# A change to a kernel

A Trainium2 kernel in raw Bass. Each change is traced through the code before it is run; then its result is given, and at the end why.

## The inputs

From the reference program:

~~~python
D_MODEL = 1024
BATCH = 1
SEQ = 512
DEPTH = 1
DEC_BATCH = 1
DEC_SEQ = 1024
PAST_LEN = 128
GRID_W = 64
N_ATTN_HEADS = 8
HEAD_DIM = 64
ATTN_WIDTH = N_ATTN_HEADS * HEAD_DIM
WIN_ROWS_MAX = 8
WIN_COLS = 16
CONV_WIDTH = D_MODEL - ATTN_WIDTH
CONV_GROUPS = 8
CONV_K = 31
IN_COLS = 3 * ATTN_WIDTH + 2 * CONV_WIDTH
N_EXPERTS = 16
EC_FACTOR = 2
D_EXPERT = 2816
N_MOD = 6
EPS = 1e-6
kernel_name = "hymba_na_conformer_ec_encoder"
_drawn_inputs = setup_inputs
def setup_inputs(seed: int = 0) -> dict:
    key = jax.random.key(seed)
    ks = jax.random.split(key, 24)
    f32 = jnp.float32
    nrm = lambda k, shape, s: (jax.random.normal(k, shape, f32) * s).astype(f32)
    return {
        "x_prompt": nrm(ks[0], (BATCH, SEQ, D_MODEL), 1.0),
        "x_sample": nrm(ks[1], (DEC_BATCH, DEC_SEQ, D_MODEL), 1.0),
        "c_prompt": nrm(ks[2], (BATCH, D_MODEL), 1.0),
        "c_sample": nrm(ks[3], (DEC_BATCH, D_MODEL), 1.0),
        "ada_w": nrm(ks[4], (D_MODEL, N_MOD * D_MODEL), 0.5 * D_MODEL ** -0.5),
        "ada_b": nrm(ks[5], (N_MOD * D_MODEL,), 0.01),
        "norm1_g": 1.0 + nrm(ks[6], (D_MODEL,), 0.01),
        "w_in": nrm(ks[7], (D_MODEL, IN_COLS), D_MODEL ** -0.5),
        "q_norm_g": 1.0 + nrm(ks[8], (HEAD_DIM,), 0.01),
        "k_norm_g": 1.0 + nrm(ks[9], (HEAD_DIM,), 0.01),
        "rpb": nrm(ks[10], (N_ATTN_HEADS, 2 * WIN_ROWS_MAX - 1, 2 * WIN_COLS - 1), 0.1),
        "conv_w": nrm(ks[11], (CONV_K, CONV_WIDTH), CONV_K ** -0.5),
        "conv_b": nrm(ks[12], (CONV_WIDTH,), 0.01),
        "conv_ln_g": 1.0 + nrm(ks[13], (CONV_WIDTH,), 0.01),
        "conv_ln_b": nrm(ks[14], (CONV_WIDTH,), 0.01),
        "w_out": nrm(ks[15], (D_MODEL, D_MODEL), D_MODEL ** -0.5),
        "norm2_g": 1.0 + nrm(ks[16], (D_MODEL,), 0.01),
        "w_router": nrm(ks[17], (D_MODEL, N_EXPERTS), D_MODEL ** -0.5),
        "w_gate": nrm(ks[18], (N_EXPERTS, D_MODEL, D_EXPERT), D_MODEL ** -0.5),
        "w_up": nrm(ks[19], (N_EXPERTS, D_MODEL, D_EXPERT), D_MODEL ** -0.5),
        "w_down": nrm(ks[20], (N_EXPERTS, D_EXPERT, D_MODEL), D_EXPERT ** -0.5),
    }
def setup_inputs(seed=0):
    import zlib
    import numpy as np
    out = dict(_drawn_inputs(seed))
    spreads = {}
    factors = {'ada_b': 6.957,
     'norm1_g': 8.0,
     'q_norm_g': 8.0,
     'k_norm_g': 8.0,
     'rpb': 8.0,
     'conv_b': 8.0,
     'conv_ln_g': 8.0,
     'conv_ln_b': 29.766,
     'norm2_g': 8.0}
    for name, (base, spread) in spreads.items():
        noise = np.random.default_rng([zlib.crc32(name.encode()), seed]).standard_normal(out[name].shape)
        drawn = base * np.exp(spread * noise) if base else spread * noise
        out[name] = jnp.asarray(drawn.astype(out[name].dtype))
    for name, factor in factors.items():
        out[name] = (out[name] * factor).astype(out[name].dtype)
    return out
~~~

## The kernel

This version passes the check below. Parts that the changes do not touch are left out, as marked.

~~~python
from contextlib import ExitStack
import numpy as np
import concourse.bass as bass
from concourse import mybir
F32 = mybir.dt.float32
F32R = mybir.dt.float32r
U32 = mybir.dt.uint32
ALU = mybir.AluOpType
ACT = mybir.ActivationFunctionType
AX = mybir.AxisListType
P = 128
D = 1024
KD = D // P
PROMPT, SAMPLE = 512, 1024
TOKENS = PROMPT + SAMPLE
# ... lines 16 to 18 left out
HEADS, DH = 8, 64
WA = HEADS * DH
WC = D - WA
IN_COLS = 3 * WA + 2 * WC
GRID_W, WIN_ROWS, WIN_COLS = 64, 8, 16
# ... lines 24 to 33 left out
Q_COLS, K_COLS = 16, 32
COL_BLOCKS = GRID_W // Q_COLS
KEY_COL0 = [min(max(Q_COLS * j - WIN_COLS // 2, 0), GRID_W - K_COLS) for j in range(COL_BLOCKS)]
ROW_SETS = [(0, 0, 0, 8, 8, 0), (PROMPT, 0, 0, 12, 16, 256), (PROMPT, 8, 4, 12, 16, 640)]
PATTERN = [0, 1, 1, 2]
BIAS_COLS = 1024
BLOCKS = [(s, j) for s in range(3) for j in range(COL_BLOCKS)]
V_ROWS = [(0, 0), (0, 4), (PROMPT, 0), (PROMPT, 4), (PROMPT, 8), (PROMPT, 12)]
def group(tile):
    return 0 if tile * P < PROMPT else 1
def program(nc, A, outs):
    g = ExitStack()
    sems = {}
    def sem(name):
        if name not in sems:
            sems[name] = g.enter_context(nc.semaphore(name))
        return sems[name]
# ... lines 51 to 55 left out
    v_d = dram("v_d", [TOKENS, WA])
    xhat_d = dram("xhat_d", [TOKENS, D])
    y_d = [outs[0].rearrange("b l d -> (b l) d"), outs[1].rearrange("b l d -> (b l) d")]
    x_d = [A["x_prompt"].rearrange("b l d -> (b l) d"), A["x_sample"].rearrange("b l d -> (b l) d")]
# ... lines 60 to 66 left out
    with g:
        ident = sb(g, "ident", [P, P])
# ... lines 69 to 72 left out
        qkg = sb(g, "qkg", [P, 2])
# ... lines 74 to 76 left out
        front(nc, A, sem, sb, ps, ada_d, rows_of, x_d, qk_d, conv_d, v_d,
              ident, ones64, eps_col, vecs, convp, qkg, modv, a1, a2)
        affT = sb(g, "affT", [48, SAMPLE])
        o_ctx = ExitStack()
        with o_ctx:
            attn = sb(o_ctx, "attn", [P, 4, TOKENS])
            attend(nc, A, sem, sb, ps, qk_d, v_d, ident, attn)
            mix(nc, A, sem, sb, ps, rows_of, x_d, y_d, ada_d, conv_d, xhat_d, ident, eps_col, modv, a2, affT, attn)
        experts(nc, A, sem, sb, ps, y_d, ada_d, xhat_d, ident, modv, a2, affT)
# ... lines 86 to 105 left out
def front(nc, A, sem, sb, ps, ada_d, rows_of, x_d, qk_d, conv_d, v_d,
          ident, ones64, eps_col, vecs, convp, qkg, modv, a1, a2):
    XR, WR, AR = 3, 3, 3
    CG = 4
    GC = D // CG
# ... lines 111 to 115 left out
    consts, c_loaded, const_set, cs_ready = sem("consts_loaded"), sem("c_loaded"), sem("const_set"), sem("cs_ready")
    qkg_ready = sem("qkg_ready")
# ... lines 118 to 147 left out
    with ExitStack() as c:
# ... lines 149 to 156 left out
        cs = sb(c, "cs", [P, KD, P // CG])
# ... lines 158 to 165 left out
        def view(at, *dims):
            size = 1
            for d in dims:
                size *= d
            flat_view = shared[:, at:at + size]
            if len(dims) == 1:
                return flat_view
            if len(dims) == 2:
                return flat_view.rearrange("p (a b) -> p a b", b=dims[1])
            return flat_view.rearrange("p (a b c) -> p a b c", b=dims[1], c=dims[2])
        aw = [view(i * 4 * D, 4, D) for i in range(AR)]
        xt = view(AR * 4 * D, XR, D)
        xn = view((AR * 4 + XR) * D, 2, D)
        sqz, zg = view(0, 2, TOKENS), view(2 * TOKENS, 2, TOKENS)
        rr, lnr = view(4 * TOKENS, TOKENS), view(5 * TOKENS, TOKENS)
        at = 6 * TOKENS
        u1, acc1, sg, u0, acc0 = (view(at, UW), view(at + UW, AW), view(at + UW + AW, TOKENS),
                                  view(at + UW + AW + TOKENS, UW), view(at + 2 * UW + AW + TOKENS, AW))
        u, acc = (u0, u1), (acc0, acc1)
        U_P, U_S = 0, PROMPT + 2 * PAD
        A_P, A_S = 0, PROMPT + 2 * PAD
        aw_v = A["ada_w"].rearrange("(p k) n -> p k n", k=KD)
# ... lines 188 to 194 stand in the diff
            return psS[:, m % 2, 256:512].rearrange("p (b g r) -> p g b r", g=CG, r=P // CG)[:, :, :, grp]
        def by_k(ap):
            return ap.rearrange("p (g b) -> p g b", b=2)
        def load_w(sp, ct):
            if ct >= WR:
                sp.wait_ge(w_lo_ready, ct - WR + 1)
            kind, j = Z_TILES[ct]
            col = Z_COL0[kind] + j * P
            sp.dma_start(w_raw[:, ct % WR], w_v[:, :, col:col + P]).then_inc(w_loaded[ct % WR], 16)
        def split_hi(act, ct):
            act.wait_ge(w_loaded[ct % WR], 16 * (ct // WR + 1))
            if ct >= 2:
                act.wait_ge(z_done, ct - 1)
            act.activation(w_hi[:, ct % 2], w_raw[:, ct % WR], ACT.Copy).then_inc(w_hi_ready, 1)
        def split_lo(dve, ct):
            dve.wait_ge(w_hi_ready, ct + 1)
            dve.tensor_tensor(w_lo[:, ct % 2], w_raw[:, ct % WR], w_hi[:, ct % 2].bitcast(F32),
                              ALU.subtract).then_inc(w_lo_ready, 1)
        def chunk(n):
            return slice(n * 512, (n + 1) * 512)
        def parts(store):
            return 2 if store[1] == "conv" else 1
        def conv_cols(n):
            at = A_P if n == 0 else A_S + (n - 1) * 512
            return slice(at, at + 512)
        def by_block(ap):
            return ap.rearrange("p (r j c) -> p j r c", j=COL_BLOCKS, c=Q_COLS)
        with nc.Block() as block:
            @block.sync
            def _(sp):
                def load_x(t):
                    if t >= XR:
                        sp.wait_ge(xn_ready, t - XR + 1)
                    sp.dma_start(xt[:, t % XR, :], rows_of(x_d, t)).then_inc(x_loaded[t % XR], 16)
                def load_aw(i):
                    if i >= AR:
                        sp.wait_ge(ada_half, i - AR + 1)
                    m, half = divmod(i, 2)
                    sp.dma_start(aw[i % AR], aw_v[:, 4 * half:4 * half + 4, m * D:(m + 1) * D]).then_inc(aw_loaded[i % AR], 16)
                def store_gate(m, order):
                    sp.wait_ge(ada_row, order)
                    for g in range(CG):
                        sp.dma_start(ada_v[m, g], ada_sb[32 * g:32 * g + 2, m % 2, :]).then_inc(ada_stored, 16)
# ... lines 238 to 243 stand in the diff
                load_x(3)
                load_aw(1)
                load_x(4)
                load_x(5)
                load_aw(2)
                load_x(6)
                load_x(7)
                load_x(8)
                load_aw(3)
                load_x(9)
                load_x(10)
                load_x(11)
                for ct in range(WR):
                    load_w(sp, ct)
                load_aw(4)
                load_aw(5)
                load_w(sp, 3)
                load_aw(6)
                load_aw(7)
                load_w(sp, 4)
# ... lines 264 to 270 left out
                for s in range(NZ + 3):
# ... lines 272 to 274 left out
                    while n < len(stores) and stores[n][0] == s:
# ... lines 276 to 280 left out
                        elif what == "v":
                            sp.wait_ge(v_out, NCH * (Z_TILES[i][1] + 1))
                            sp.dma_start(v_d.rearrange("(t p) c -> p t c", p=P)[:, :, Z_TILES[i][1] * P:(Z_TILES[i][1] + 1) * P],
# ... lines 284 to 292 left out
                sp.wait_ge(ada_stored, 16 * CG * 2)
                for i in range(3):
                    sp.wait_ge(stored[i], 16 * sum(parts(stores[n]) for n in range(i, len(stores), 3)))
            def wait_store(eng, what, i):
                n = store_no[(what, i)]
                eng.wait_ge(stored[n % 3], 16 * sum(parts(stores[m]) for m in range(n % 3, n + 1, 3)))
            def wait_row(eng, s):
                was = [i for i in range(s % 2, s, 2) if Z_TILES[i][0] in "qkv"]
                if was:
                    wait_store(eng, "v" if Z_TILES[was[-1]][0] == "v" else "qk", was[-1])
            @block.tensor
            def _(pe):
                done = [0]
                def turn_x(t):
# ... lines 307 to 309 left out
                    for k in range(KD):
                        mm = pe.transpose(psZ[:, 2 * (t % 3) + k // 4, (k % 4) * P:(k % 4 + 1) * P],
                                          xn[:, t % 2, k * P:(k + 1) * P], ident[:, :])
                    mm.then_inc(xT_done, 1)
                def ada(i):
# ... lines 315 to 321 left out
                    for k in range(4):
                        for g in range(CG):
                            mm = pe.matmul(psS[32 * g:32 * g + 32, m % 2, 0:GC], cs[:, 4 * half + k, :],
                                           aw[i % AR][:, k, g * GC:(g + 1) * GC], start=(half == 0 and k == 0),
                                           stop=(half == 1 and k == 3))
                    mm.then_inc(ada_half, 1)
                def turn_mod(m):
                    pe.wait_ge(ada_row, m + 1)
                    for b in range(2):
                        mm = pe.transpose(psS[:, m % 2, 256 + b * P:256 + (b + 1) * P], ada_sb[:, m % 2, b * P:(b + 1) * P], ident[:, :])
                    mm.then_inc(ada_turned, 1)
                def z_part(s, n, k):
                    bank = psZ[:, 3 * (s % 2) + n, :]
                    pe.matmul(bank, w_hi[:, s % 2, k, :], h_hi[:, k, chunk(n)], start=(k == 0), stop=False)
                    pe.matmul(bank, w_hi[:, s % 2, k, :], h_lo[:, k, chunk(n)], start=False, stop=False)
                    return pe.matmul(bank, w_lo[:, s % 2, k, :], h_hi[:, k, chunk(n)], start=False, stop=(k == KD - 1))
                def side(job):
                    i = index[job]
                    if i >= 2:
                        was, wj, wn = flat[i - 2][1]
                        if was in ("var", "ss"):
                            pe.wait_ge(side_act, sum(s_act[:i - 1]))
                        elif was == "mean":
                            pe.wait_ge(ln_cent, NCH * wj + wn + 1)
# ... lines 346 to 351 stand in the diff
                    bank = psS[:, i % 2, :]
                    if kind == "mean":
                        pe.wait_ge(conv_taps, CONV_K * (j + 1))
                        mm = pe.matmul(bank, ones64[:, :], acc[j % 2][:, conv_cols(n)], start=True, stop=True)
                    elif kind == "var":
                        pe.wait_ge(ln_sq, NCH * j + n + 1)
                        mm = pe.matmul(bank, ones64[:, :], lnr[:, chunk(n)], start=True, stop=True)
                    elif kind == "ss":
                        pe.wait_ge(z_act, sum(acts[:j + 1]))
                        mm = pe.matmul(bank, ones64[:, :], sqz[:, j % 2, chunk(n)], start=True, stop=True)
                    else:
                        pe.wait_ge(z_act, sum(acts[:j + 1]))
                        for b in range(4):
                            mm = pe.transpose(bank[:, b * P:(b + 1) * P],
                                              sqz[:, j % 2, (4 * n + b) * P:(4 * n + b + 1) * P], ident[:, :])
# ... lines 367 to 373 stand in the diff
                pe.wait_ge(cs_ready, 1)
                ada(0)
                turn_x(3)
                ada(1)
                turn_x(4)
                turn_x(5)
                turn_mod(0)
                ada(2)
                turn_x(6)
                turn_x(7)
                turn_x(8)
                ada(3)
                turn_x(9)
                turn_mod(1)
                turn_x(10)
                turn_x(11)
                pe.wait_ge(xT_out, TILES)
                pe.wait_ge(w_lo_ready, 2)
                for k in range(KD - 2):
                    pe.wait_ge(h_lo_ready, k + 1)
# ... lines 394 to 406 left out
                for s in range(2, NZ + 3):
                    todo = list(jobs[s])
                    per = -(-len(todo) // NCH)
                    for n in range(NCH):
                        if s < NZ:
                            if n == 0:
                                pe.wait_ge(w_lo_ready, s + 1)
                                if acts[s - 2]:
                                    pe.wait_ge(z_act, sum(acts[:s - 1]))
                                if dves[s - 2]:
                                    pe.wait_ge(z_dve, sum(dves[:s - 1]))
                            for k in range(KD):
                                mm = z_part(s, n, k)
                            if n == NCH - 1:
                                mm.then_inc(z_done, 1)
                        if s == 2 and n == 0:
                            turn_mod(3)
                            ada(8)
                        elif s == 2 and n == 1:
                            ada(9)
                        elif s == 2 and n == 2:
                            ada(10)
                        elif s == 3 and n == 0:
                            turn_mod(4)
                            ada(11)
                        for job in todo[per * n:per * (n + 1)]:
# ... lines 433 to 446 stand in the diff
                    if t < TILES:
                        act.wait_ge(x_loaded[t % XR], 16 * (t // XR + 1))
                        if t >= 2:
                            act.wait_ge(xT_done, t - 1)
                        act.activation(xn[:, t % 2, :], xt[:, t % XR, :], ACT.Square,
                                       accum_out=st[:, 0, t:t + 1]).then_inc(sq_done, 1)
                        act.wait_ge(ms_done, t + 1)
                        act.activation(st[:, 2, t:t + 1], st[:, 1, t:t + 1], ACT.Sqrt).then_inc(rt_done, 1)
                    if 1 <= t <= TILES:
                        u_ = t - 1
                        act.wait_ge(xT_done, u_ + 1)
                        act.activation(xhT[:, :, u_ * P:(u_ + 1) * P],
                                       psZ[:, 2 * (u_ % 3):2 * (u_ % 3) + 2, :].rearrange("p a b -> p (a b)").rearrange("p (k q) -> p k q", q=P),
                                       ACT.Copy).then_inc(xT_out, 1)
                split_hi(act, 0)
                split_hi(act, 1)
                act.wait_ge(mod_ready, MOD_COUNT[1])
                act.wait_ge(xT_out, TILES)
                for k in range(KD):
                    for grp, cols in ((0, slice(0, PROMPT)), (1, slice(PROMPT, TOKENS))):
                        m = act.activation(h_hi[:, k, cols], xhT[:, k, cols], ACT.Identity,
                                           bias=modv[:, grp, 0, k:k + 1], scale=a1[:, grp, k:k + 1])
                    m.then_inc(h_hi_ready, 1)
                for s in range(NZ + 3):
                    if 1 <= s and s + 1 < NZ:
                        split_hi(act, s + 1)
                    for job in jobs[s]:
# ... lines 474 to 479 left out
                        if kind in ("var", "ss"):
                            act.wait_ge(side_done, i + 1)
                            row = lnr if kind == "var" else rr
                            act.activation(row[:, chunk(n)], psS[:, i % 2, :], ACT.Ln, bias=eps_col[:, :]).then_inc(side_act, 1)
# ... lines 484 to 501 left out
                    for j in range(4):
                        if s == CONV_DONE[j] + 2:
                            act.wait_ge(ln_norm, NCH * (j + 1))
                            act.activation(acc[j % 2], acc[j % 2], ACT.Silu, bias=convp[:, j, CONV_K + 2:CONV_K + 3],
                                           scale=convp[:, j, CONV_K + 1:CONV_K + 2]).then_inc(ln_out, 1)
                    if s < NZ:
# ... lines 508 to 515 left out
                        elif kind in "qk":
                            act.activation(sqz[:, s % 2, :], prods, ACT.Square)
                            wait_row(act, s)
                            if kind == "q":
                                act.wait_ge(qkg_ready, 1)
                                for n in range(NCH):
                                    m = act.activation(zg[:, s % 2, chunk(n)].rearrange("p (j r c) -> p j r c", j=COL_BLOCKS, c=Q_COLS),
                                                       by_block(psZ[:, 3 * (s % 2) + n, :]), ACT.Identity, scale=qkg[:, 0:1])
                                m.then_inc(z_act, 1)
                            else:
                                act.activation(zg[:, s % 2, :], prods, ACT.Identity, scale=qkg[:, 1:2]).then_inc(z_act, 1)
# ... lines 527 to 529 left out
            def _(pool):
# ... lines 531 to 533 left out
                for at in (U_P, U_P + PAD + PROMPT, U_S, U_S + PAD + SAMPLE):
                    m = pool.memset(u0[:, at:at + PAD], 0.0)
                m.then_inc(pads_set, 1)
                pool.wait_ge(ada_half, HALVES)
                for at in (U_P, U_P + PAD + PROMPT, U_S, U_S + PAD + SAMPLE):
                    m = pool.memset(u1[:, at:at + PAD], 0.0)
                m.then_inc(pads_set, 1)
            def tap(dve, j, t):
                src, dst = u[j % 2][:, t:t + AW], acc[j % 2]
                if t == 0:
                    dve.tensor_scalar(dst, src, convp[:, j, 0:1], convp[:, j, CONV_K:CONV_K + 1],
                                      ALU.mult, ALU.add).then_inc(conv_taps, 1)
                else:
                    dve.wait_ge(conv_taps, CONV_K * j + t)
                    dve.scalar_tensor_tensor(out=dst, in0=src, scalar=convp[:, j, t:t + 1], in1=dst,
                                             op0=ALU.mult, op1=ALU.add).then_inc(conv_taps, 1)
            @block.vector
            def _(dve):
                taps = 0
                def ada_rows(m):
                    dve.wait_ge(ada_half, 2 * m + 2)
                    if m >= 2:
                        if m - 2 in GATES:
                            dve.wait_ge(ada_stored, 16 * CG)
                        else:
                            dve.wait_ge(ada_turned, MOD_TURN[m - 2])
                    dve.tensor_tensor(ada_sb[:, m % 2, :], rows_at(m), ada_b2[:, m, :], ALU.add).then_inc(ada_row, 1)
                def mod(m):
                    dve.wait_ge(ada_turned, MOD_TURN[m])
                    for grp in range(2):
                        if m in (0, 3):
                            dve.tensor_copy(by_k(modv[:, grp, 0 if m == 0 else 2, :]), turned_at(m, grp)).then_inc(mod_ready, 1)
                        else:
# ... lines 567 to 574 stand in the diff
                    dve.wait_ge(rt_done, t + 1)
                    dve.reciprocal(st[:, 3, t:t + 1], st[:, 2, t:t + 1]).then_inc(r_done, 1)
# ... lines 577 to 582 stand in the diff
                    elif t == 9:
                        ada_rows(1)
                mod(1)
                split_lo(dve, 0)
                split_lo(dve, 1)
                for k in range(KD):
                    dve.wait_ge(h_hi_ready, k + 1)
                    for grp, cols in ((0, slice(0, PROMPT)), (1, slice(PROMPT, TOKENS))):
                        m = dve.tensor_scalar(xhT[:, k, cols], xhT[:, k, cols], a1[:, grp, k:k + 1], modv[:, grp, 0, k:k + 1],
                                              ALU.mult, ALU.add)
                    m.then_inc(hm_ready, 1)
                    dve.wait_ge(hm_ready, k + 1)
                    dve.tensor_tensor(h_lo[:, k, :], xhT[:, k, :], h_hi[:, k, :].bitcast(F32), ALU.subtract).then_inc(h_lo_ready, 1)
                ada_rows(2)
                for s in range(1, NZ + 3):
                    if s + 1 < NZ:
                        split_lo(dve, s + 1)
                    if s == 2:
                        ada_rows(3)
                    for part in range(NCH):
                        for _ in range(TAPS_PART[part]):
# ... lines 604 to 627 left out
                    for job in jobs[s]:
                        kind, j, n = job
                        if kind == "var":
                            dve.wait_ge(ln_r, NCH * j + n + 1)
                            dve.tensor_tensor(acc[j % 2][:, conv_cols(n)], acc[j % 2][:, conv_cols(n)], lnr[:, chunk(n)],
                                              ALU.mult).then_inc(ln_norm, 1)
                        elif kind == "ss":
                            before = sum(1 for k, _ in Z_TILES[:j] if k in "qk")
                            dve.wait_ge(qk_r, NCH * before + n + 1)
                            out, r = zg[:, j % 2, chunk(n)], rr[:, chunk(n)]
                            if Z_TILES[j][0] == "q":
                                out, r = out.rearrange("p (j r c) -> p j r c", j=COL_BLOCKS, c=Q_COLS), by_block(r)
                            dve.tensor_tensor(out, out, r, ALU.mult).then_inc(qk_out, 1)
                    if s < NZ:
                        kind, j = Z_TILES[s]
                        if kind == "value":
                            dve.wait_ge(z_done, s + 1)
                            dve.wait_ge(z_act, sum(acts[:s + 1]))
                            dve.wait_ge(pads_set, min(j + 1, 2))
                            if j >= 2:
                                dve.wait_ge(conv_taps, CONV_K * (j - 1))
                            p0 = psZ[:, 3 * (s % 2), :]
                            p1 = psZ[:, 3 * (s % 2) + 1:3 * (s % 2) + 3, :].rearrange("p a b -> p (a b)")
                            dve.tensor_tensor(u[j % 2][:, U_P + PAD:U_P + PAD + PROMPT], p0, sg[:, 0:PROMPT], ALU.mult)
                            dve.tensor_tensor(u[j % 2][:, U_S + PAD:U_S + PAD + SAMPLE], p1, sg[:, PROMPT:TOKENS],
                                              ALU.mult).then_inc(z_dve, 1)
def attend(nc, A, sem, sb, ps, qk_d, v_d, ident, attn):
    NB = len(BLOCKS)
    UNITS = HEADS * NB
# ... lines 657 to 663 stand in the diff
    pT_done, pT_out, o_done, r_ready, o_out = sem("pT_done"), sem("pT_out"), sem("o_done"), sem("r_ready"), sem("o_out")
    with ExitStack() as c:
        qk = sb(c, "qk", [P, 8, TOKENS])
        v = sb(c, "v", [P, len(V_ROWS) * COL_BLOCKS, WA])
        bias = sb(c, "bias", [P, 4, 3, BIAS_COLS])
        sc = sb(c, "sc", [P, 2, 384])
        pr = sb(c, "pr", [P, PR, 384])
        pT = sb(c, "pT", [P, 2, 3, 2, P])
        nm = sb(c, "nm", [P, 4])
        sm = sb(c, "sm", [P, 4])
        rs = sb(c, "rs", [P, 4])
        psS = ps(c, "psSc", [P, 4, 512])
        psT = ps(c, "psPT", [P, 2, 512])
        psO = ps(c, "psOh", [P, 2, 512])
        def unit(i):
# ... lines 679 to 710 stand in the diff
                    h, b, s, j = unit(i)
                    t0, qr, kr, rows, _, _ = ROW_SETS[s]
                    if b == 0 and h % 2 == 0:
                        pe.wait_ge(qk_loaded[h // 2], 32)
                    if i >= 4:
                        pe.wait_ge(s_biased, i - 3)
                    lo = DH * (h % 2)
                    at = t0 + qr * GRID_W + j * P
                    q = qk[lo:lo + DH, h // 2, at:at + P]
                    k = qk[lo:lo + DH, 4 + h // 2, t0 + kr * GRID_W:t0 + (kr + rows) * GRID_W].rearrange(
                        "p (r c) -> p r c", c=GRID_W)[:, :, KEY_COL0[j]:KEY_COL0[j] + K_COLS]
                    pe.matmul(psS[:, i % 4, 0:rows * K_COLS], q, k, start=True, stop=True).then_inc(s_done, 1)
                def turn(i):
                    pe.wait_ge(p_scaled, i + 1)
                    if i >= 2:
                        pe.wait_ge(pT_out, i // 2)
                    for m in range(ROW_SETS[unit(i)[2]][3] // 4):
                        mm = pe.transpose(psT[:, i % 2, m * P:(m + 1) * P], pr[:, i % PR, m * P:(m + 1) * P], ident[:, :])
                    mm.then_inc(pT_done, 1)
                def pv(u):
                    h, b, s, j = unit(2 * u)
# ... lines 732 to 740 stand in the diff
                        for w in range(2):
                            mm = pe.matmul(psO[w * DH:(w + 1) * DH, u % 2, 0:P],
                                           v[:, (first + m) * COL_BLOCKS + j, (h + w) * DH:(h + w + 1) * DH], pT[:, u % 2, m, w, :],
                                           start=(m == 0), stop=(m == rows // 4 - 1))
                    mm.then_inc(o_done, 1)
                for u in range(PAIRS + 3):
                    if u < PAIRS:
                        scores(2 * u)
                        scores(2 * u + 1)
                    if u >= 3:
                        pv(u - 3)
                    if 2 <= u < PAIRS + 2:
                        turn(2 * u - 4)
                        turn(2 * u - 3)
            @block.vector
            def _(dve):
                for u in range(PAIRS + 4):
                    if u < PAIRS:
# ... lines 759 to 767 stand in the diff
                                dve.wait_ge(p_ready, i - 1)
                            dve.tensor_tensor_reduce(out=sc[:, i % 2, 0:w], in0=psS[:, i % 4, 0:w],
                                                     in1=bias[:, (h + i % 2) % 4, PATTERN[j], at:at + w], scale=-1.0, scalar=3e38,
                                                     op0=ALU.add, op1=ALU.min, accum_out=nm[:, i % 4:i % 4 + 1]).then_inc(s_biased, 1)
                    if 1 <= u < PAIRS + 1:
                        e = 2 * (u - 1)
                        w = ROW_SETS[unit(e)[2]][3] * K_COLS
                        dve.wait_ge(p_ready, e + 2)
                        dve.reciprocal(rs[:, e % 4:e % 4 + 2], sm[:, e % 4:e % 4 + 2]).then_inc(r_ready, 1)
                        dve.wait_ge(r_ready, u)
                        for i in (e, e + 1):
                            dve.tensor_scalar(pr[:, i % PR, 0:w], pr[:, i % PR, 0:w], rs[:, i % 4:i % 4 + 1], None,
                                              ALU.mult).then_inc(p_scaled, 1)
                    if u >= 4:
                        o = u - 4
                        h, b, s, j = unit(2 * o)
                        t0, qr = ROW_SETS[s][:2]
                        dve.wait_ge(o_done, o + 1)
                        out = attn[:, h // 2, t0 + qr * GRID_W:t0 + (qr + 8) * GRID_W].rearrange(
                            "p (r c) -> p r c", c=GRID_W)[:, :, j * Q_COLS:(j + 1) * Q_COLS]
# ... lines 788 to 795 stand in the diff
                        for i in (2 * u, 2 * u + 1):
                            act.wait_ge(s_biased, i + 1)
                            if i >= PR:
                                act.wait_ge(pT_done, i - PR + 1)
                            if i >= 4:
                                act.wait_ge(r_ready, (i - 4) // 2 + 1)
                            act.activation(pr[:, i % PR, 0:w], sc[:, i % 2, 0:w], ACT.Exp, bias=nm[:, i % 4:i % 4 + 1], scale=-1.0,
                                           accum_out=sm[:, i % 4:i % 4 + 1]).then_inc(p_ready, 1)
                    if u >= 2:
                        o = u - 2
                        n = ROW_SETS[unit(2 * o)[2]][3] // 4
                        act.wait_ge(pT_done, 2 * o + 2)
                        if o >= 2:
                            act.wait_ge(o_done, o - 1)
                        act.activation(pT[:, o % 2, 0:n, :, :].rearrange("p m w q -> p w m q"),
                                       psT[:, :, 0:n * P].rearrange("p w (m q) -> p w m q", q=P), ACT.Copy).then_inc(pT_out, 1)
def mix(nc, A, sem, sb, ps, rows_of, x_d, y_d, ada_d, conv_d, xhat_d, ident, eps_col, modv, a2, affT, attn):
    XR = 3
    conv_loaded = [sem(f"conv_loaded{i}") for i in range(NCH)]
    gate_loaded = sem("gate1_loaded")
    w_loaded = [sem(f"w_out_loaded{i}") for i in range(KD)]
# ... lines 817 to 826 left out
    with ExitStack() as c:
# ... lines 828 to 844 left out
        with nc.Block() as block:
            @block.sync
            def _(sp):
# ... lines 848 to 851 left out
                for k in range(KD):
                    sp.dma_start(w_raw[:, k, :], A["w_out"][k * P:(k + 1) * P, :]).then_inc(w_loaded[k], 16)
                for grp in range(2):
                    sp.dma_start(gate1[:, grp, :], ada_d[grp:grp + 1, 2 * D:3 * D].to_broadcast([P, D])).then_inc(gate_loaded, 16)
                sp.dma_start(wr[:, :, :], A["w_router"].rearrange("(k p) n -> p k n", k=KD)).then_inc(wr_loaded, 16)
# ... lines 857 to 881 left out
            def _(pe):
                for s in range(TILES + 3):
# ... lines 884 to 896 left out
                    if 1 <= s < TILES + 1:
# ... lines 898 to 901 left out
                        for k in range(KD):
                            mm = pe.transpose(psT[:, k // 4, (k % 4) * P:(k % 4 + 1) * P], xh[:, t % 2, k * P:(k + 1) * P], ident[:, :])
# ... lines 904 to 912 left out
                    if s >= 3:
# ... lines 914 to 917 left out
                        pe.transpose(psL[0:48, 1, 0:P], af[:, t % 2, :], ident[:, :]).then_inc(aff_t, 1)
            @block.scalar
            def _(act):
# ... lines 921 to 931 left out
                for s in range(TILES + 2):
                    if s + 1 < TILES:
                        split(s + 1)
                    if 1 <= s < TILES + 1:
# ... lines 936 to 944 left out
                        for k in range(KD):
                            m = act.activation(h2[:, t % 2, k, :], psT[:, k // 4, (k % 4) * P:(k % 4 + 1) * P], ACT.Identity,
                                               bias=modv[:, group(t), 2, k:k + 1], scale=a2[:, group(t), k:k + 1])
                        m.then_inc(h2_ready, 1)
                    if s >= 2:
# ... lines 950 to 953 left out
                        act.activation(ex[:, t % 2, :], psL[:, 0, 0:EXPERTS], ACT.Exp, bias=lg[:, 1, t % 2:t % 2 + 1],
                                       accum_out=lg[:, 2, t % 2:t % 2 + 1]).then_inc(l_exp, 1)
            @block.vector
            def _(dve):
# ... lines 958 to 970 left out
                for s in range(TILES + 3):
                    if s + 1 < TILES:
                        split(s + 1)
                    if 1 <= s < TILES + 1:
# ... lines 975 to 979 left out
                        dve.tensor_tensor(tg, psO[:, 2 * (t % 2):2 * (t % 2) + 2, :].rearrange("p a b -> p (a b)"),
                                          gate1[:, group(t), :], ALU.mult).then_inc(gated, 1)
# ... lines 982 to 984 left out
                        dve.tensor_scalar(st[:, 1, t:t + 1], st[:, 0, t:t + 1], 1.0 / D, EPS, ALU.mult, ALU.add).then_inc(ms_done, 1)
# ... lines 986 to 991 left out
                        dve.tensor_scalar(xh[:, t % 2, :], xt[:, t % XR, :], st[:, 3, t:t + 1], None, ALU.mult).then_inc(xh_ready, 1)
                    if 2 <= s < TILES + 2:
# ... lines 994 to 997 left out
                        dve.tensor_scalar(lg[:, 1, t % 2:t % 2 + 1], lg[:, 0, t % 2:t % 2 + 1], -1.0, None, ALU.mult).then_inc(l_neg, 1)
# ... lines 999 to 1001 left out
                        at = 32 * group(t)
# ... lines 1003 to 1006 left out
                        dve.tensor_scalar(af[:, t % 2, at:at + EXPERTS], ex[:, t % 2, :], lg[:, 3, t % 2:t % 2 + 1], None,
                                          ALU.mult).then_inc(aff_ready, 1)
# ... lines 1009 to 1015 left out
def experts(nc, A, sem, sb, ps, y_d, ada_d, xhat_d, ident, modv, a2, affT):
# ... lines 1017 to 1039 left out
    with ExitStack() as c:
# ... lines 1041 to 1070 left out
        w_gu = A["w_gu"]
        w_dn = A["w_down"].rearrange("e (c t p) d -> e c p t d", c=CHUNKS, t=2)
        with nc.Block() as block:
            @block.sync
            def _(sp):
                for grp in range(2):
                    sp.dma_start(gate2[:, grp, :], ada_d[grp:grp + 1, 5 * D:6 * D].to_broadcast([P, D])).then_inc(gate_loaded, 16)
                def load_gu(e, ci, first):
                    back = last_user(ci, RING_GU, CHUNKS)
                    if not (first and back < 0):
# ... lines 1081 to 1083 left out
                def load_dn(e, ci, first):
                    back = last_user(ci, RING_DN, CHUNKS)
                    if not (first and back < 0):
# ... lines 1087 to 1089 left out
                def loads(e, first):
                    for ci in range(CHUNKS):
                        load_gu(e, ci, first)
                        if ci >= 1:
                            load_dn(e, ci - 1, first)
                    load_dn(e, CHUNKS - 1, first)
# ... lines 1096 to 1099 left out
            def _(pe):
                pe.wait_ge(top_v, ROUNDS)
                pe.transpose(psG[:, 0, 0:48], vals[:, :], ident[0:48, 0:48]).then_inc(tT_done, 1)
                pe.wait_ge(idx_f, 1)
                pe.transpose(psG[:, 1, 0:48], idxf[:, :], ident[0:48, 0:48]).then_inc(tT_done, 1)
                def turn(k, bank):
                    pe.transpose(psG[:, bank, 2 * CAP:2 * CAP + P], xg_s[:, k * P:(k + 1) * P], ident[:, :])
                    pe.transpose(psG[:, bank + 1, 2 * CAP:2 * CAP + P], xg_p[:, k * P:(k + 1) * P],
                                 ident[:, :]).then_inc(x_turned, 1)
# ... lines 1109 to 1116 left out
                def gate_up(e, i, first, last):
# ... lines 1118 to 1121 left out
                    if not (first and i < 2):
                        pe.wait_ge(gu_sum, n - 1)
                    if turned_in(i) is not None and not last:
# ... lines 1125 to 1140 left out
                def down(e, i, first):
# ... lines 1142 to 1144 left out
                    if i == 0 and not first:
                        pe.wait_ge(y_scaled, 3 * e)
                    st, en = i == 0, i == FT - 1
                    s_hi, pp, s_lo = (hs[:, i % HS, at * P:(at + 1) * P] for at in range(3))
# ... lines 1149 to 1156 left out
                def expert(e, first, last):
                    for i in range(FT - 2):
                        gate_up(e, i, first, last)
                        if i >= BEHIND:
                            down(e, i - BEHIND, first)
                    gate_up(e, FT - 2, first, last)
                    gate_up(e, FT - 1, first, last)
                    for i in range(FT - 2 - BEHIND, FT):
                        down(e, i, first)
# ... lines 1166 to 1168 left out
            def _(pool):
# ... lines 1170 to 1194 left out
                def expert(e, last):
# ... lines 1196 to 1199 left out
                    if not last:
# ... lines 1201 to 1205 left out
                    if not last:
# ... lines 1207 to 1211 left out
            def splits(e, i, last):
                if i + AHEAD < FT:
                    return e, i + AHEAD
                return None if last else (e + 1, i + AHEAD - FT)
            @block.scalar
            def _(act):
                def stage(k, bank):
                    for grp, b, cols in ((1, bank, slice(0, P)), (0, bank + 1, slice(P, CAP))):
                        m = act.activation(xst[:, k, cols], psG[:, b, 2 * CAP:2 * CAP + cols.stop - cols.start], ACT.Identity,
                                           bias=modv[:, grp, 2, k:k + 1], scale=a2[:, grp, k:k + 1])
# ... lines 1222 to 1229 left out
                def hi_down(e, i, first):
# ... lines 1231 to 1236 left out
                    if not (first and back < 0):
# ... lines 1238 to 1246 left out
                def step(e, i, first, last):
                    a = i % 2
                    n = e * FT + i
                    nxt = splits(e, i, last)
                    act.wait_ge(gu_done, n + 1)
                    if turned_in(i) is not None and not last:
# ... lines 1253 to 1262 left out
                    if i == FT - 1:
                        hi_down(e, i, first)
                    back = last_user(i, HS, FT)
                    if not (first and back < 0):
# ... lines 1267 to 1269 left out
                    if i < FT - 1:
                        hi_down(e, i, first)
# ... lines 1272 to 1274 left out
                def expert(e, first, last):
                    for i in range(FT):
                        if i == 0 and not first:
                            yhalf(e - 1)
                        step(e, i, first, last)
# ... lines 1280 to 1292 left out
            def _(dve):
# ... lines 1294 to 1318 left out
                def y_out(e):
# ... lines 1320 to 1324 left out
                    dve.scalar_tensor_tensor(out=ye[:, :], in0=psY[:, 0:2, :].rearrange("p a b -> p (a b)"), scalar=gnow[:, 1:2],
                                             in1=gate2[:, 1, :], op0=ALU.mult, op1=ALU.mult)
# ... lines 1327 to 1329 left out
                    dve.scalar_tensor_tensor(out=yp[:, :], in0=yp[:, :], scalar=gnow[0:CAP_P, 0:1],
                                             in1=gate2[0:CAP_P, 0, :], op0=ALU.mult, op1=ALU.mult).then_inc(y_scaled, 1)
                def step(e, i, first, last):
                    a = i % 2
                    n = e * FT + i
                    nxt = splits(e, i, last)
                    dve.wait_ge(gu_low, n + 1)
                    if not (first and i < 2):
# ... lines 1338 to 1345 left out
                    dve.tensor_tensor(hid[:, a, :], sl[:, a, :], gu[:, a, 1, :], ALU.mult).then_inc(hid_done, 1)
# ... lines 1347 to 1357 left out
                def expert(e, first, last):
                    for i in range(FT):
                        if i == 0 and not first:
                            y_out(e - 1)
                        step(e, i, first, last)
# ... lines 1363 to 1374 left out
def bias_layout(rpb):
    padded = np.concatenate([rpb.reshape(HEADS, -1), np.full((HEADS, 1), NEG, rpb.dtype)], axis=1)
    off = rpb.shape[1] * rpb.shape[2]
    where = np.full((P, 3, BIAS_COLS), off, np.int64)
    for t0, qr0, kr0, rows, grid_rows, at in ROW_SETS:
        for j in (0, 1, 3):
            for q in range(P):
                r, cq = qr0 + q // Q_COLS, j * Q_COLS + q % Q_COLS
                rs = min(max(r - WIN_ROWS // 2, 0), grid_rows - WIN_ROWS)
                cs = min(max(cq - WIN_COLS // 2, 0), GRID_W - WIN_COLS)
                for kr in range(rs, rs + WIN_ROWS):
                    a = (kr - r + WIN_ROWS - 1) * (2 * WIN_COLS - 1) + (cs - cq + WIN_COLS - 1)
                    b = at + (kr - kr0) * K_COLS + cs - KEY_COL0[j]
                    where[q, PATTERN[j], b:b + WIN_COLS] = np.arange(a, a + WIN_COLS)
    return np.ascontiguousarray(padded[:, where])
def lay_out(inputs):
# ... lines 1391 to 1395 left out
    a["ident"] = np.eye(P, dtype=np.float32)
    a["ones64"] = np.kron(np.eye(P // DH), np.full((DH, DH), 1.0 / DH)).astype(np.float32)
    a["qk_gain"] = np.stack([np.tile(np.asarray(inputs[n]), P // DH) for n in ("q_norm_g", "k_norm_g")], axis=1)
# ... lines 1399 to 1401 left out
    a["bias"] = bias_layout(np.asarray(inputs["rpb"]))
# ... lines 1403 to 1421 left out
~~~

## The check

Each version is built for the chip and then run in the instruction-level simulator with its race detector on. The run must end, and the outputs must be finite and agree with the reference within bounds. A version can fail by a data race, a semaphore race, a deadlock, NaN or inf, wrong values, a read of memory that it has not written, or a refusal by the build. The simulator fills memory that was never written with NaN and refuses most reads of bytes that still belong to an earlier tile.

## Change 1, to the kernel above

~~~diff
--- before.py
+++ after.py
@@ -188,7 +188,7 @@
         b_v = A["ada_b"].rearrange("(m g n) -> g m n", g=CG, n=GC)
         ada_v = ada_d.rearrange("r (m g n) -> m g r n", g=CG, n=GC)
         w_v = A["w_in"].rearrange("(k p) n -> p k n", k=KD)
-        CONSTS = 16 * (5 + CG)
+        CONSTS = 16 * (4 + CG)
         def rows_at(m):
             return psS[:, m % 2, 0:GC]
         def turned_at(m, grp):
@@ -238,6 +238,7 @@
                 for i, name in enumerate(("c_prompt", "c_sample")):
                     sp.dma_start(cT[:, i, :], A[name].rearrange("b (p k) -> (b p) k", k=KD)).then_inc(c_loaded, 16)
                 load_x(0)
+                sp.dma_start(ident[:, :], A["ident"]).then_inc(c_loaded, 16)
                 load_x(1)
                 load_x(2)
                 load_aw(0)
@@ -346,6 +347,7 @@
                         else:
                             pe.wait_ge(v_out, NCH * Z_TILES[wj][1] + wn + 1)
                     else:
+                        pe.wait_ge(consts, CONSTS)
                         pe.wait_ge(ada_row, MODS)
                         pe.wait_ge(mod_ready, MOD_COUNT[4])
                     kind, j, n = job
@@ -367,7 +369,7 @@
                     mm.then_inc(side_done, 1)
                     assert i == done[0]
                     done[0] += 1
-                pe.wait_ge(consts, CONSTS)
+                pe.wait_ge(c_loaded, 48)
                 turn_x(0)
                 turn_x(1)
                 turn_x(2)
@@ -433,14 +435,13 @@
                             side(job)
             @block.scalar
             def _(act):
-                act.dma_start(ident[:, :], A["ident"]).then_inc(consts, 16)
                 act.dma_start(vecs[:, 0:2 * KD], A["norm_gains"]).then_inc(consts, 16)
                 for g in range(CG):
                     act.dma_start(ada_b2[32 * g:32 * g + 32], b_v[g:g + 1].to_broadcast([32, MODS, GC])).then_inc(consts, 16)
                 act.dma_start(ones64[:, :], A["ones64"]).then_inc(consts, 16)
                 act.dma_start(convp[:, :, :], A["conv_pack"]).then_inc(consts, 16)
                 act.dma_start(qkg[:, :], A["qk_gain"]).then_inc(consts, 16)
-                act.wait_ge(c_loaded, 32)
+                act.wait_ge(c_loaded, 48)
                 act.wait_ge(const_set, 2)
                 act.activation(cs[:, :, 0:2].rearrange("p k r -> p r k"), cT[:, :, :], ACT.Silu).then_inc(cs_ready, 1)
                 for t in range(TILES + 3):
@@ -567,8 +568,6 @@
                             out, gain = (a1, vecs[:, 0:KD]) if m == 1 else (a2, vecs[:, KD:2 * KD])
                             dve.scalar_tensor_tensor(out=by_k(out[:, grp, :]), in0=turned_at(m, grp), scalar=1.0, in1=by_k(gain),
                                                      op0=ALU.add, op1=ALU.mult).then_inc(mod_ready, 1)
-                dve.wait_ge(consts, CONSTS)
-                dve.tensor_scalar(qkg[:, 0:1], qkg[:, 0:1], DH ** -0.5, None, ALU.mult).then_inc(qkg_ready, 1)
                 for t in range(TILES):
                     dve.wait_ge(sq_done, t + 1)
                     dve.tensor_scalar(st[:, 1, t:t + 1], st[:, 0, t:t + 1], 1.0 / D, EPS, ALU.mult, ALU.add).then_inc(ms_done, 1)
@@ -577,6 +576,8 @@
                     dve.wait_ge(r_done, t + 1)
                     dve.tensor_scalar(xn[:, t % 2, :], xt[:, t % XR, :], st[:, 3, t:t + 1], None, ALU.mult).then_inc(xn_ready, 1)
                     if t == 5:
+                        dve.wait_ge(consts, CONSTS)
+                        dve.tensor_scalar(qkg[:, 0:1], qkg[:, 0:1], DH ** -0.5, None, ALU.mult).then_inc(qkg_ready, 1)
                         ada_rows(0)
                     elif t == 8:
                         mod(0)
@@ -657,7 +658,7 @@
     PAIRS = UNITS // 2
     PR = 6
     qk_loaded = [sem(f"qk_loaded{i}") for i in range(4)]
-    v_loaded = [sem(f"v_loaded{i}") for i in range(len(V_ROWS))]
+    v_loaded = [sem(f"v_loaded{i}") for i in range(COL_BLOCKS)]
     bias_loaded = [sem(f"bias_loaded{i}") for i in range(4)]
     s_done, s_biased, p_ready, p_scaled = (
         sem("s_done"), sem("s_biased"), sem("p_ready"), sem("p_scaled"))
@@ -679,32 +680,31 @@
             u, w = divmod(i, 2)
             t, b = divmod(u, NB)
             return 2 * t + w, b, *BLOCKS[b]
-        def load_v(eng, n):
-            t0, r0 = V_ROWS[n]
-            for j in range(COL_BLOCKS):
-                for r in range(4):
-                    at = t0 + (r0 + r) * GRID_W + KEY_COL0[j]
-                    eng.dma_start(v[r * K_COLS:(r + 1) * K_COLS, n * COL_BLOCKS + j, :],
-                                  v_d[at:at + K_COLS, :]).then_inc(v_loaded[n], 16)
+        v_rows = v_d.rearrange("(n r c) d -> r c n d", r=4, c=GRID_W)
+        def load_v(eng, j):
+            for r in range(4):
+                eng.dma_start(v[r * K_COLS:(r + 1) * K_COLS, :, :].rearrange("p (n j) d -> p n j d", j=COL_BLOCKS)[:, :, j, :],
+                              v_rows[r, KEY_COL0[j]:KEY_COL0[j] + K_COLS]).then_inc(v_loaded[j], 16)
         with nc.Block() as block:
             @block.sync
             def _(sp):
                 def heads(t):
                     for w in range(2):
                         sp.dma_start(qk[:, 4 * w + t, :], qk_d[4 * w + t]).then_inc(qk_loaded[t], 16)
-                def biases(h):
-                    if h >= 4:
+                def biases(h, first, last):
+                    if h >= 4 and first == 0:
                         sp.wait_ge(s_biased, 2 * NB * (h // 2 - 1))
-                    sp.dma_start(bias[:, h % 4], A["bias"][h]).then_inc(bias_loaded[h % 4], 16)
+                    sp.dma_start(bias[:, h % 4, :, first:last], A["bias"][h][:, :, first:last]).then_inc(bias_loaded[h % 4], 16)
                 heads(0)
-                biases(0)
-                biases(1)
-                for n in range(2, len(V_ROWS)):
-                    load_v(sp, n)
+                for h in range(2):
+                    biases(h, 0, 256)
+                for h in range(2):
+                    biases(h, 256, BIAS_COLS)
                 for t in range(1, 4):
                     heads(t)
-                for h in range(2, HEADS):
-                    biases(h)
+                    for h in (2 * t, 2 * t + 1):
+                        biases(h, 0, 256)
+                        biases(h, 256, BIAS_COLS)
             @block.tensor
             def _(pe):
                 def scores(i):
@@ -732,9 +732,8 @@
                     t0, qr, kr, rows, _, _ = ROW_SETS[s]
                     first = V_ROWS.index((t0, kr))
                     pe.wait_ge(pT_out, u + 1)
-                    if h == 0 and j == 0:
-                        for m in range(rows // 4):
-                            pe.wait_ge(v_loaded[first + m], 16 * 4 * COL_BLOCKS)
+                    if u < COL_BLOCKS:
+                        pe.wait_ge(v_loaded[j], 16 * 4)
                     if u >= 2:
                         pe.wait_ge(o_out, u - 1)
                     for m in range(rows // 4):
@@ -759,9 +758,9 @@
                         h, b, s, j = unit(2 * u)
                         w = ROW_SETS[s][3] * K_COLS
                         at = ROW_SETS[s][5]
-                        if b == 0:
-                            dve.wait_ge(bias_loaded[h % 4], 16 * (h // 4 + 1))
-                            dve.wait_ge(bias_loaded[(h + 1) % 4], 16 * (h // 4 + 1))
+                        if j == 0 and s <= 1:
+                            for a in (h, h + 1):
+                                dve.wait_ge(bias_loaded[a % 4], 16 * (2 * (a // 4) + s + 1))
                         for i in (2 * u, 2 * u + 1):
                             dve.wait_ge(s_done, i + 1)
                             if i >= 2:
@@ -788,8 +787,8 @@
                         dve.tensor_copy(out, psO[:, o % 2, 0:P].rearrange("p (r c) -> p r c", c=Q_COLS)).then_inc(o_out, 1)
             @block.scalar
             def _(act):
-                load_v(act, 0)
-                load_v(act, 1)
+                for j in range(COL_BLOCKS):
+                    load_v(act, j)
                 for u in range(PAIRS + 2):
                     if u < PAIRS:
                         w = ROW_SETS[unit(2 * u)[2]][3] * K_COLS
~~~

### Trace

1. Hunks in order.
- `CONSTS` goes from `16 * (5 + CG)` = 144 to `16 * (4 + CG)` = 128.
- SP loads `ident` after `load_x(0)`, incrementing `c_loaded`.
- PE `side`, branch `i < 2`: gains a wait on `consts`.
- PE start: waits on `c_loaded` 48 instead of `consts`.
- ACT: drops its `ident` load and waits on `c_loaded` 48.
- DVE: the `consts` wait and the `qkg` scaling move to t == 5.
- attend: `v_loaded` has 4 semaphores, indexed by j; `load_v` takes j and issues four DMAs.
- attend SP: each head's bias load is split into columns 0:256 and 256:1024, both on `bias_loaded[h % 4]`; `heads(t)` is interleaved.
- PE `pv`: the v wait is for u < 4.
- DVE: the bias wait is at j == 0, s <= 1, with a new formula.
- ACT: issues all `load_v`.

2. Constants. The remaining `consts` increments are `vecs` 1, `ada_b2` 4, `ones64` 1, `convp` 1 and `qkg` 1: 8 DMAs, 128. `c_loaded` gets `c_prompt`, `c_sample` and `ident`: 48. Both printed waits ask for the whole total, so no subset of the DMAs can meet them. Any use in left-out lines cannot be read.

3. Does PE read a constant too early? `turn_x(0)` reads `ident`, covered by `pe.wait_ge(c_loaded, 48)`. `turn_mod` reads `ident` too. `ones64` is read only in `side`, and job i = 0 takes the else branch containing `pe.wait_ge(consts, CONSTS)`. Later jobs follow it on PE. The order of reads holds.

4. DVE at t = 0..4 uses immediates `1.0 / D` and `EPS`, plus `st`, `xt` and `xn`: no constant. At t = 5 the wait precedes `ada_rows(0)`, the first reader of `ada_b2`; `vecs` is first read in `mod(1)`. Can this stall? The constant DMAs stand at the top of ACT with no wait before them, so no cycle arises. ACT reads `qkg[:, 0:1]` after `qkg_ready`. It reads `qkg[:, 1:2]` after `mod_ready` at `MOD_COUNT[1]`, whose DVE increments follow the `consts` wait. `convp` on ACT in the printed Silu comes after `ln_norm`, also downstream of DVE.

5. V addresses. `v_rows` gives token = 256n + 64r + c, n = 0..5. The old address was t0 + (r0 + r) * 64 + KEY_COL0[j], and t0 + 64 * r0 over `V_ROWS` is 0, 256, 512, 768, 1024, 1280 = 256n. These agree. The source is [32, 6, 512]; the destination, after selecting j, is [32, 6, 512] with slots 4n + j. Partitions come from dim 0, r * 32 to r * 32 + 32, so later steps stay within a partition. Four r values fill all 128 partitions.

6. V waits. For u = 0..3, `unit(2 * u)` gives t = 0, b = u, so s = 0 and j = u. Each waits `v_loaded[j]` at 64, the total of that semaphore's four DMAs. After u = 3 all n and all j are loaded, so u = 4 (s = 1, j = 0) and later need nothing. The full total makes the sharing of one semaphore harmless here. The sources in `v_d` were drained by `sp.wait_ge(stored[i], ...)` at the end of the earlier block.

7. SP progress in attend. The sequence is heads(0), bias 0 and 1 first parts, then their second parts, heads(1), bias 2 and 3, heads(2). Bias 4 then waits `s_biased` 2 * 12 * 1 = 24, which needs units 0..23 only: heads pair 0, bias slots 0 and 1, all issued. After bias 5 comes heads(3), then bias 6 waits 48, needing units 24..47, whose inputs `heads(1)` and bias 2, 3 are issued. There is no cycle. Slot reuse: head 4 overwrites slot 0 after unit 23 is biased, and its second part follows on SP behind the same wait. Ordered.

8. Bias columns. s = 0 reads at 0, w = 8 * 32 = 256; s = 1 reads 256:640; s = 2 reads 640:1024. The split at 256 matches the reads. The s = 1 wait for a = 0 is 16 * (0 + 1 + 1) = 32, both DMAs complete, which also covers s = 2.

9. Is the s = 0 wait sound? For u = 0 it is `bias_loaded[0]` >= 16 * (0 + 0 + 1) = 16. Before it can pass, SP has possibly issued
- `biases(0, 0, 256)`: +16 on `bias_loaded[0]`,
- `biases(1, 0, 256)`: +16 on `bias_loaded[1]`,
- `biases(0, 256, BIAS_COLS)`: +16 on `bias_loaded[0]`.

The `if h >= 4 and first == 0` guard means that no SP wait lies between the first and third. Both DMAs for head 0 are in flight on one semaphore. The Trainium skill's DMA page says that each SDMA engine posts its own +1, that completion is not FIFO per issuing engine, and that two in-flight DMAs sharing a semaphore can let a wait for the first pass early. Here, with a 128-partition outer dim, each uses 16 engines: 12 increments from the first and 4 from the second make 16 while four engines' shares of columns 0:256 are still missing. Being issued on one SP queue is no closure.

10. The same holds later. For a = 2, `biases(2, 0, 256)` and `biases(2, 256, BIAS_COLS)` are adjacent on SP, and the wait is 16. For a = 4, slot 0 stands at 32 once head 0 is finished; both parts are issued after the 24-wait, and the wait is 16 * (2 + 0 + 1) = 48 of a final 64. Every s = 0 bias wait has an intermediate threshold that increments of either part can meet. The consumer, `tensor_tensor_reduce` with `in1=bias[..., at:at + w]`, would read columns whose DMA is not proven landed.

11. The other intermediate waits printed differ. `x_loaded[t % XR]` has its next load held by `xn_ready`, `aw_loaded` by `ada_half`, and `w_loaded` by `w_lo_ready`. The old bias loads had one DMA per slot between consumptions. The new pair has no such holding wait.

12. Weighing. Constants, V layout, V waits and queue progress all close. The only fault found is the partial wait on `bias_loaded`. It is present in the structure on every schedule, though wrong data appears only if completions mix. The detector would be expected to meet it as a wait satisfiable by different increments at the first bias wait in attend, ahead of the data race on `bias` that follows from it. Forecast: a semaphore race.

Verdict before the run: it fails with a semaphore race (chance of passing: 8 in 100).

### Result

The version failed with a semaphore race.

~~~text
SemaphoreRace: DVE (I-4307) waits for semaphore $157 bias_loaded0 >= 16, which can be met by SP (I-3283) (incremented it to 16) and also by SP (I-3285) (incremented it to 32): on hardware the wait may pass after either.
~~~

## Trying a fix

Step 9 found this: SP I-3283 and I-3285 are head 0's two column loads, and the DVE I-4307 threshold of 16 on `bias_loaded0` accepts either. Each column part needs its own semaphore; one per pair of heads and part keeps four and allows full-total waits.

~~~diff
--- before.py
+++ after.py
@@ -695,5 +695,6 @@
                     if h >= 4 and first == 0:
                         sp.wait_ge(s_biased, 2 * NB * (h // 2 - 1))
-                    sp.dma_start(bias[:, h % 4, :, first:last], A["bias"][h][:, :, first:last]).then_inc(bias_loaded[h % 4], 16)
+                    sp.dma_start(bias[:, h % 4, :, first:last], A["bias"][h][:, :, first:last]).then_inc(
+                        bias_loaded[2 * (h // 2 % 2) + min(first, 1)], 16)
                 heads(0)
                 for h in range(2):
@@ -760,6 +761,5 @@
                         at = ROW_SETS[s][5]
                         if j == 0 and s <= 1:
-                            for a in (h, h + 1):
-                                dve.wait_ge(bias_loaded[a % 4], 16 * (2 * (a // 4) + s + 1))
+                            dve.wait_ge(bias_loaded[2 * (h // 2 % 2) + s], 32 * (h // 4 + 1))
                         for i in (2 * u, 2 * u + 1):
                             dve.wait_ge(s_done, i + 1)
~~~

Each semaphore now gets two DMAs per pair of heads, and the wait asks for both. The next two on it, for heads 4 and 5 or 6 and 7, follow SP's wait on `s_biased`, which follows both DVE bias waits of the earlier pair. The totals are 32, then 64, and no semaphore is added. The remaining risk is a fault in the moved constants or the V loads that this race hid; the trace's checks of them hold on the printed lines. Chance of passing: 91 in 100.

The patched version passed the check.

The run confirms that giving each column part of a pair of heads its own semaphore removes the race, and that the check finds no second fault behind it; the patched version was not run on a chip. The patch cures the fault. It keeps the split at column 256 and the interleaved loads. It adds no wait for another head's loads, since DVE already waited for both heads of the pair at these places. The moved constants and the V loads passed with it and were not tested alone.

## Why change 1 failed

The rule is that a wait for part of what several unordered DMAs add to one semaphore does not say which of them has landed. It comes from the message and from the Trainium skill's DMA page. Before the change, one DMA carried a head's whole bias, and `s_biased` held back the slot's next load. A chip can be harmed: `tensor_tensor_reduce` may read columns that have not landed (not run).

The trace in hindsight. The forecast was right, with the right cause. Step 9 decided it, and step 10's thresholds recount correctly.

Steps 2, 3 and 4 could not see left-out users of the constants; the patched version keeps those edits, so the result of its run settles them for the check. It does the same for the `v_rows` layout, the full-total waits of 64 on `v_loaded`, and SP's progress, closed in steps 5 to 7. The data race on `bias` that step 12 puts behind the semaphore race was not reported; the patched version does not have it.

To carry over. When one DMA is split into pieces so that a consumer can start on the first, check whether the pieces share a semaphore while in flight: only a wait for their full total is sound, so a wait for part of it needs a separate semaphore or an ordering that holds back the later piece.
